# A change to a kernel

A Trainium2 kernel in raw Bass for eight cores. Each change is traced through the code before it is run; then its result is given, and at the end why.

## The inputs

From the reference program:

~~~python
D_MODEL = 1024
BATCH = 2
SEQ = 16384
DEPTH = 4
DEC_BATCH = 8
DEC_SEQ = 32
PAST_LEN = 4096
CHUNK = 64
D_MIX = D_MODEL
D_A = D_MIX // 2
N_A_HEADS = 4
A_HEAD_DIM = D_A // N_A_HEADS
GMLP_CHUNK = 128
D_B = D_MIX // 4
POOL_WINDOWS = (2, 4, 8, 16)
N_POOL_GROUPS = len(POOL_WINDOWS)
POOL_GROUP = D_B // N_POOL_GROUPS
POOL_HIST = max(POOL_WINDOWS) - 1
D_C = D_MIX - D_A - D_B
CONV_W = 3
CONV_HIST = CONV_W - 1
D_IN = 2 * D_A + D_B + 3 * D_C
D_FF = 11 * D_MODEL // 4
EPS = 1e-6
kernel_name = 'hybrid_stream_gmlp_pool_shortconv'
def setup_inputs(seed: int = 0) -> dict:
    key = jax.random.key(seed)
    ks = jax.random.split(key, 24)
    f32 = jnp.float32
    nrm = lambda k, s, sc: jax.random.normal(k, s, f32) * sc
    return {
        'x_prompt': nrm(ks[0], (BATCH, SEQ, D_MODEL), 1.0),
        'x_sample': nrm(ks[1], (DEC_BATCH, DEC_SEQ, D_MODEL), 1.0),
        'state_pool': nrm(ks[2], (DEPTH, DEC_BATCH, POOL_HIST, D_B), 1.0),
        'state_conv': nrm(ks[3], (DEPTH, DEC_BATCH, CONV_HIST, D_C), 1.0),
        'state_ffn_conv': nrm(ks[4], (DEPTH, DEC_BATCH, CONV_HIST, 2 * D_FF), 1.0),
        'norm1_g': 1.0 + nrm(ks[5], (DEPTH, D_MODEL), 0.02),
        'w_in': nrm(ks[6], (DEPTH, D_MODEL, D_IN), D_MODEL ** -0.5),
        'w_s': nrm(ks[7], (DEPTH, N_A_HEADS, GMLP_CHUNK, GMLP_CHUNK), 0.5 * GMLP_CHUNK ** -0.5),
        'b_s': 1.0 + nrm(ks[8], (DEPTH, N_A_HEADS, GMLP_CHUNK), 0.1),
        'w_pool': nrm(ks[9], (DEPTH, N_POOL_GROUPS, POOL_GROUP, POOL_GROUP), POOL_GROUP ** -0.5),
        'pool_scale': 1.0 + nrm(ks[10], (DEPTH, D_B), 0.1),
        'w_conv': nrm(ks[11], (DEPTH, CONV_W, D_C), CONV_W ** -0.5),
        'w_out': nrm(ks[12], (DEPTH, D_MIX, D_MODEL), D_MIX ** -0.5),
        'norm2_g': 1.0 + nrm(ks[13], (DEPTH, D_MODEL), 0.02),
        'w_up': nrm(ks[14], (DEPTH, D_MODEL, 2 * D_FF), D_MODEL ** -0.5),
        'w_fconv': nrm(ks[15], (DEPTH, CONV_W, 2 * D_FF), CONV_W ** -0.5),
        'b_fconv': nrm(ks[16], (DEPTH, 2 * D_FF), 0.02),
        'w_down': nrm(ks[17], (DEPTH, D_FF, D_MODEL), D_FF ** -0.5),
        'final_g': 1.0 + nrm(ks[18], (D_MODEL,), 0.02),
    }
~~~

## The kernel

This version passes the check below. Parts that the changes do not touch are left out, as marked.

~~~python
import numpy as np
import concourse.bass as bass
import concourse.mybir as mybir
from concourse.bass_utils import run_bass_kernel_spmd
F32 = mybir.dt.float32
BF16 = mybir.dt.bfloat16
F16 = mybir.dt.float16
ALU = mybir.AluOpType
AF = mybir.ActivationFunctionType
D = 1024
KC = 8
DEPTH = 4
DFF = 2816
NJ = 22
NCH = 44
# ... lines 16 to 19 left out
HALO = 384
# ... lines 21 to 31 left out
LC = SHIFT + GAP + SAMP
BSW = 128 + LC
# ... lines 34 to 38 left out
O_WF = O_WCV + DEPTH * 2 * 3
O_BF = O_WF + DEPTH * NCH * 3
# ... lines 41 to 46 left out
class Tile:
    def __init__(self, idx, tok0, T, cut, last, out=None):
# ... lines 49 to 62 left out
        self.first = idx == 0
        self.last = last
        self.nreal = T - (GAP + SAMP if last else 0)
        self.px = PX if last else 0
        self.xn = "x%d" % (idx % 2)
    def units(self, start, cut):
# ... lines 69 to 74 left out
def make_tiles():
    ts = [Tile(0, 0, 1024, (576, 640, 704, 704), False, out=(128, 256, 384, 384))]
    for i in range(1, 4):
        ts.append(Tile(i, 1024 + 896 * (i - 1), 896, (448,) * DEPTH, False))
    t0 = 1024 + 896 * 3
    ts.append(Tile(4, t0, NTOK - t0 + GAP + SAMP, (410,) * DEPTH, True))
    return ts
class Count:
    def __init__(self, step=1):
        self.handle, self.step, self.n, self.at, self.was = None, step, 0, {}, {}
    def inc(self, *key):
        self.n += self.step
        self.at[key] = self.n
        return self.handle, self.step
    def also(self, *key):
        self.at[key] = self.n
    def again(self, handle):
        self.handle, self.n, self.was, self.at = handle, 0, self.at, {}
class Queue:
# ... lines 94 to 96 left out
    def wait_ge(self, count, *key):
        if count.handle is None:
            return
        v = count.was[key]
        if self.seen.get(count, 0) < v:
            self.seen[count] = v
            self.e.wait_ge(count.handle, v)
# ... lines 104 to 106 left out
    def matmul(self, *a, **k):
        return self
    def activation(self, *a, **k):
        return self
# ... lines 111 to 122 left out
    def then_inc(self, *a):
        return self
# ... lines 125 to 127 left out
        self.at = at
# ... lines 129 to 134 left out
NP = NJ // 2
# ... lines 136 to 143 left out
def build():
    nc = bass.Bass("TRN2", target_bir_lowering=False)
    tiles = TILES
# ... lines 147 to 160 left out
    bs2_d = din("bs2", [128, DEPTH * BSW])
# ... lines 162 to 181 left out
    bs2 = sb("bs2_b", [128, DEPTH * BSW], BF16)
    wpool = sb("wpool_b", [128, DEPTH * 2, 128], BF16)
    ones_b = sb("ones_b", [128, 128], BF16)
# ... lines 185 to 220 left out
    T = TW
# ... lines 222 to 233 left out
    s_f = [[cv.skip([128, 2, FW], F32) for _ in range(NF)] for _ in range(2)]
# ... lines 235 to 239 left out
    hid_t = cv.view(s_hid)
    at = [0]
    u_b, P, A1, A2, acc, Q, d_b, hid, ycat = [Cols(b_, at) for b_ in (u_b, P, A1, A2, acc, Q, d_b, hid_t, ycat_t)]
    fscr = [[cv.view(s) for s in r] for r in s_f]
    nq = [cv.t[:, nqo + i * SQW:nqo + (i + 1) * SQW] for i in range(6)]
    ycf = ycat_t[:].rearrange("p a b -> p (a b)").bitcast(F32)
    TN = max(t.T - t.cut[l] for t in tiles for l in range(DEPTH))
    N3, N4 = 7, 6
    hflat = h[:].rearrange("p a b -> p (a b)").bitcast(BF16)
    yflat = ycat_t[:].rearrange("p a b -> p (a b)")
    f0 = s_f[0][0][0] // 2
    fflat = cv.t[:].bitcast(BF16)[:, f0:z0 // 2]
    assert (NP + N3) * TN <= KC * (2 + TMAX) and (2 * NP - N3) * TN <= z0 // 2 - f0
    yq0 = NP * TN // 2
    assert (yq0 + 2 * YQW) <= KC * TW // 2
    def blocks(flat, at_, k, n):
        return flat[:, at_ * TN:(at_ + k) * TN].rearrange("p (a b) -> p a b", a=k)[:, :, 0:n]
    def sums(name, n):
        if name == "T1":
            return [(a, b_ - a, blocks(yflat, a, b_ - a, n)) for a, b_ in T1_AT.values()]
        if name == "T2":
            return [(0, NP, blocks(hflat, 0, NP, n))]
        if name == "T3":
            return [(0, N3, blocks(hflat, NP, N3, n)), (N3, NP - N3, blocks(fflat, 0, NP - N3, n))]
        return [(0, N4, blocks(fflat, NP - N3, N4, n)), (N4, NP - N4, blocks(fflat, NP - N3 + N4, NP - N4, n))]
    zq = cv.t[:, z0 // 4:z0 // 4 + 2 * YQW]
    yq = [zq[:, i * YQW:(i + 1) * YQW] for i in range(2)] + [ycf[:, yq0 + i * YQW:yq0 + (i + 1) * YQW] for i in range(2)]
    xflat = xbuf[1][:].rearrange("p a b -> p (a b)")
    ioff = [0]
    def ix(n, dt=F32):
        o = ioff[0]
        ioff[0] += n if dt == F32 else (n + 1) // 2
        assert ioff[0] <= KC * T1
        return xflat[:, o:o + n] if dt == F32 else xflat[:, o:ioff[0]].bitcast(BF16)[:, 0:n]
    wsTf = ix(DEPTH * 4 * 128).rearrange("p (a b) -> p a b", a=DEPTH * 4)
    maskt = ix(128)
    wsCf = ix(DEPTH * 4 * LC).rearrange("p (a b) -> p a b", a=DEPTH * 4)
    maskC = ix(LC)
    bsf = ix(DEPTH * BSW)
    bsh = ix(DEPTH * BSW, BF16)
    bsr = ix(DEPTH * BSW)
    sffn = ix(DEPTH * NCH * 2).rearrange("p (a b) -> p a b", b=2)
    ftmp = ix(DEPTH * NCH).rearrange("p (a b) -> p a b", b=1)
    dum = sb("dum", [128, 1], F32)
    accb = sb("accb", [128, 3, SQW], BF16)
# ... lines 285 to 290 stand in the diff
        return xbuf[t.idx % 2]
    def block_id(ti, l, i):
        return BLOCKS * (DEPTH * ti + l) + i
    def block_src(i):
        l, b = i // BLOCKS % DEPTH, i % BLOCKS
        if b < B_V:
            return w_in_d[l, b]
        if b < B_U:
            return w_v_d[l, b - B_V]
        if b < B_G:
            return w_in_d[l, 3 + b - B_U]
        if b == B_G:
            return w_in_d[l, 5]
        if b < B_UP:
            return w_out_d[l, b - B_O]
        if b < B_DN:
            return w_up_d[l, b - B_UP]
        return w_dn_d[l, b - B_DN, :, 0:ring_cols(b)]
    def ring_cols(b):
        if b < B_DN or (b - B_DN) % 3 < 2:
            return SLOT
        return 12 * 128
    def quadrants(ti, l, g, s_):
        pa, pb = SLOT_PAIRS[s_]
        w = ringv(block_id(ti, l, B_DN + 3 * g + s_))
        return [w[:, q * (pb - pa) * 128:(q + 1) * (pb - pa) * 128] for q in range(4)]
    def ringv(i):
        return ring[:, i % NSLOT, 0:ring_cols(i % BLOCKS)]
    def in_range(t, l, gi, s):
        if gi == 0:
            return (t.F[l] if s == 2 else t.Q[l]), t.cin[l]
        return t.cin[l], t.T
    def chunks(t, l):
        return [(a, min(128, t.T - a)) for a in range(t.V[l], t.T, 128)]
    def pieces(q0, q1):
        out = []
        a = q0
        while a < q1:
            cs = a // 128 * 128
            out.append((cs, a, min(cs + 128, q1)))
            a = out[-1][2]
# ... lines 332 to 337 stand in the diff
        m = t.D[l] + (t.T - t.D[l]) // 2
        return [(t.D[l], m), (m, t.T)]
    def ffn_items(t, l):
        out = []
        u = ffn_units(t, l)
        fs = 0
        for j0, j1, us in ((0, NFRONT, (0,)), (0, NFRONT, (1,)), (NFRONT, NJ - NBACK, (2,)),
                           (NJ - NBACK, NJ, (0,)), (NJ - NBACK, NJ, (1,))):
            for j in range(j0, j1):
                w = halves(t, l) if us[0] == 2 else [u[us[0]]]
                out.append((j, us[0], w, fs // 2 % NF, fs % 2))
                fs += len(w)
        return out
    def norm_cols(n):
        ti, l, kind, gi = n
        t = tiles[ti]
        if kind == 2:
            return mix_units(t, l)[gi]
        if l == DEPTH:
            return ffn_units(t, DEPTH - 1)[gi]
        if n[:3] == (0, 0, 1):
            r = t.nranges(0, 0) + t.nranges(0, 1)
            return (r[0], r[2], r[1])[gi]
        (a, e_), = t.nranges(l, gi)
        return a, e_
    def norm_gain(n):
        ti, l, kind, gi = n
        return O_FG if l == DEPTH else (O_G1 if kind == 1 else O_G2) + l * KC
    def order(n):
        if n[2] == 1 and n[1] > 0 and n[3] == 0:
            return [m for m, gi in DN_DONE if gi == 0]
        return list(range(KC))
    summed = {}
    for t in tiles:
        for l in range(DEPTH):
            own = [(t.idx, l, 2, 0), (t.idx, l, 2, 1)]
            if l == DEPTH - 1 and not t.last:
                own += [(t.idx + 1, 0, 1, 0), (t.idx + 1, 0, 1, 1)]
            for n in own + [(t.idx, l + 1, 1, 0), (t.idx, l + 1, 1, 1)]:
                summed[n] = len(summed) % 3
    def s_by(S, g):
        return g_s if S == "S1" and g < 2 else v_s
    def after(t, l):
        return t.idx, l + 1, 1
    def left_over(t, l):
        if l:
# ... lines 384 to 390 stand in the diff
    x_in = [Count(16) for _ in range(4)]
    x_act, x_low, cst_in, wp_in, misc_out, v_out = [Count(16) for _ in range(6)]
# ... lines 393 to 399 stand in the diff
    for nm, cs in (("ring", ring_in), ("xin", x_in), ("ini", ini), ("yout", y_out)):
        for i, c_ in enumerate(cs):
            counts["%s%d" % (nm, i)] = c_
    def pe_program(pe):
# ... lines 404 to 412 stand in the diff
            ps_use[key] = b
            return b
        def weights(i):
            pe.wait_ge(ring_in[i % NSLOT], i)
            return ringv(i)
        def norm_sum(n):
            c0, c1 = norm_cols(n)
            b = bank(("sum",) + n, (a_rs,) + n)
            pe.wait_ge(v_init, "ones")
            if n[:3] == (0, 0, 1):
                src = hid_t if n[3] == 0 else ycat_t
                off = norm_cols((0, 0, 1, 1))[1] - norm_cols((0, 0, 1, 1))[0] if n[3] == 2 else 0
                for k in range(KC):
                    pe.wait_ge(*((v_sq,) if n[3] == 0 and k % 2 else (a_sq,)), *n, k)
                    ins = pe.e.matmul(ps[:, b, 0:c1 - c0], ones_b[:], src[:, k, off:off + c1 - c0], start=k == 0, stop=k == KC - 1)
            else:
                pe.wait_ge(*((g_sq,) if n[1:3] == (0, 1) else (v_sq,)), *n, "sum")
                ins = pe.e.matmul(ps[:, b, 0:c1 - c0], ones_b[:], accb[:, summed[n], 0:c1 - c0], start=True, stop=True)
            ins.then_inc(*s_sum.inc(*n))
        def features(i, j, t, l, c0, c1, key, freed, done, gi, first=False):
            wv = weights(i).rearrange("p (t k m) -> p t k m", t=2, k=KC)
            b = bank(key, freed)
            n = (t.idx, l, 1, gi)
            for k in range(KC):
                pe.wait_ge(v_h, *n, k if first and not (t.last and gi) else "all")
                ins = pe.e.matmul(ps[:, b, 0:c1 - c0], wv[:, j, k, :], h[:, k, 2 + c0:2 + c1], start=k == 0, stop=k == KC - 1)
            ins.then_inc(*done)
        def v_chunk(t, l, c_):
            t0, L = c_
            i = block_id(t.idx, l, B_V)
            w0 = weights(i).rearrange("p (k m) -> p k m", k=4)
            w1 = weights(i + 1).rearrange("p (k m) -> p k m", k=4)
            key = (t.idx, l, "v", t0 // 128)
            b = bank(key, (a_in,) + key)
            if t.idx == 0 and l == 0 and t0 < 96:
                pe.wait_ge(v_h, 0, 0, 1, 2, "all")
            pe.wait_ge(v_h, t.idx, l, 1, 0, "all")
            if t0 + L > t.cin[l]:
                pe.wait_ge(v_h, t.idx, l, 1, 1, "all")
            for k in range(KC):
                ins = pe.e.matmul(ps[0:L, b, :], h[:, k, 2 + t0:2 + t0 + L], (w0, w1)[k // 4][:, k % 4, :], start=k == 0, stop=k == KC - 1)
            ins.then_inc(*s_in.inc(*key))
        def mixer(t, l):
            ti = t.idx
            T = t.T
            for gi in range(2):
                if gi == 1:
                    for c_ in chunks(t, l):
                        if c_[0] + c_[1] <= t.cin[l]:
                            v_chunk(t, l, c_)
                for x_, (s, j) in enumerate(IN_ORDER):
                    if gi == 0 and x_ == 2:
                        for n in left_over(t, l):
                            norm_sum(n)
                    if gi == 0 and x_ == 5 and not left_over(t, l):
                        norm_sum((0, 0, 1, 2))
                        norm_sum((0, 0, 1, 1))
                    c0, c1 = in_range(t, l, gi, s)
                    key = (ti, l, gi, s, j)
                    freed = (v_q, ti, l, gi, j) if s == 1 else (a_in,) + key
                    features(block_id(ti, l, s), j, t, l, c0, c1, key, freed, s_in.inc(*key), gi, x_ == 0)
            for c_ in chunks(t, l):
# ... lines 475 to 480 stand in the diff
                    features(block_id(ti, l, B_U + m // 2), m % 2, t, l, c0, c1, key, (a_in,) + key, s_in.inc(*key), 1)
# ... lines 482 to 489 stand in the diff
                    i = 0
                    while i < len(pcs):
                        cs, a, e_ = pcs[i]
                        if cs + 128 > T:
                            pe.e.matmul(ps[:, b, a - q0:e_ - q0], ones_b[r0:r0 + 2, :], bs2[r0:r0 + 2, o_ + 128:o_ + 128 + LC],
                                        start=first_m, stop=False)
                            i += 1
                        elif a > cs or e_ < cs + 128:
                            pe.e.matmul(ps[:, b, a - q0:e_ - q0], ones_b[r0:r0 + 2, :], bs2[r0:r0 + 2, o_ + a - cs:o_ + e_ - cs],
                                        start=first_m, stop=False)
                            i += 1
                        else:
                            j_ = i
                            while j_ < len(pcs) and pcs[j_][0] + 128 <= min(T, q1):
                                j_ += 1
                            nchk = j_ - i
                            rhs = bs2[r0:r0 + 2, o_:o_ + 128]
                            bo = ps[:, b, a - q0:a - q0 + 128 * nchk]
                            if nchk > 1:
                                rhs = rhs.rearrange("p (c q) -> p c q", c=1).broadcast_to([2, nchk, 128])
                                bo = bo.rearrange("p (c q) -> p c q", c=nchk)
                            pe.e.matmul(bo, ones_b[r0:r0 + 2, :], rhs, start=first_m, stop=False)
                            i = j_
# ... lines 513 to 518 stand in the diff
                        if cs + 128 > T:
                            L, wm = T - cs, wsC
# ... lines 521 to 527 stand in the diff
                             s_mix.inc(ti, l, gi, 6 + j), 1)
                for j in range(2):
                    b = bank((ti, l, "p", gi, j), (a_mix, ti, l, gi, j))
                    pe.wait_ge(wp_in, "wp")
                    pe.wait_ge(v_d, ti, l, j)
                    pe.e.matmul(ps[:, b, 0:q1 - q0], wpool[:, l * 2 + j, :], d_b[:, j, q0:q1], start=True, stop=True).then_inc(
                        *s_mix.inc(ti, l, gi, 4 + j))
                if gi == 1:
                    norm_sum((ti, l, 2, 0))
                for m in range(KC):
                    wv = weights(block_id(ti, l, B_O + m // 2)).rearrange("p (t k m) -> p t k m", t=2, k=KC)
                    b = bank((ti, l, "o", m, gi), (v_x, ti, l, 2, m, gi))
                    for x_, k in enumerate((0, 1, 2, 3, 6, 7, 4, 5)):
                        if 4 <= k < 6:
                            pe.wait_ge(a_mix, ti, l, gi, k - 4)
                        else:
                            pe.wait_ge(v_mix, ti, l, gi, k)
                        ins = pe.e.matmul(ps[:, b, 0:q1 - q0], wv[:, m % 2, k, :], ycat[:, k, q0:q1], start=x_ == 0, stop=x_ == KC - 1)
                    ins.then_inc(*s_out.inc(ti, l, m, gi))
        def ffn(t, l):
            ti = t.idx
            for x_, (j, u, us, fi, fh) in enumerate(ffn_items(t, l)):
                wv = weights(block_id(ti, l, B_UP + j)).rearrange("p (k t m) -> p k t m", k=KC, t=2)
                n = us[0][1] - us[0][0]
                if u == 2 and turn[0] % 2:
                    turn[0] += 1
                for t_ in range(2):
                    for hf, (a, e_) in enumerate(us):
                        b = bank((ti, l, "up", j, u, t_, hf), (v_up, ti, l, j, u, t_))
                        if not t.first:
                            pe.wait_ge(a_hist, ti, l, "h")
                        for k in range(KC):
                            pe.wait_ge(v_h, ti, l, 2, min(u, 1), k if x_ == 0 and t_ == 0 else "all")
                            ins = pe.e.matmul(ps[:, b, 0:n + 2], wv[:, k, t_, :], h[:, k, a:e_ + 2], start=k == 0, stop=k == KC - 1)
                    ins.then_inc(*s_up.inc(ti, l, j, u, t_))
                if x_ == 0:
                    norm_sum((ti, l, 2, 1))
            units = ffn_units(t, l)
            nu = t.T - t.cut[l]
            ahead = l == DEPTH - 1 and not t.last
            def gate_of(k, gi):
                pe.wait_ge(g_gate, ti, l, k, 2 if NFRONT <= k < NJ - NBACK else gi)
            def product(name, g, pa=0, pb=NP):
                n = nu
                A, S, T_ = {"P1": (0, None, None), "P2": (1, None, None), "P3": (1, "S4", None), "P4": (3, None, "T4"),
                            "P5": (2, "S1", "T1"), "P6": (0, "S2", "T2"), "P7": (2, "S3", "T3")}[name]
# ... lines 574 to 577 left out
                key = (ti, l, b_name, g)
                if fresh:
                    freed = {"dA": (v_x, ti, l, 1, 2 * g + 1, 1), "dB": (v_x, ti, l, 1, 2 * g, 0), "dC": (v_x, ti, l, 1, 2 * g, 1)}
                    ps_at[key] = bank(key, freed[b_name])
                b = ps_at[key]
# ... lines 583 to 585 left out
                for p in range(pa, pb):
# ... lines 587 to 592 left out
                    if T_:
                        i_ = [x for x, (a, k, _) in enumerate(sums(T_, n)) if a <= p < a + k][0]
# ... lines 595 to 597 left out
                    else:
                        k, gi = {"P1": (p, 1), "P2": (NP + p, 1), "P3": (NP + p, 0)}[name]
                        gate_of(k, gi)
                        rhs = hid[:, k, units[gi][0]:units[gi][1]]
                    ins = pe.e.matmul(ps[:, b, 0:n], w, rhs, start=fresh and p == 0, stop=p == NP - 1,
                                      skip_group_check=name in before)
                    if name == "P4" and p in (3, 7):
                        ins.then_inc(*s_dn.inc(ti, l, name, g, p // 4))
                if pb == NP:
                    ins.then_inc(*s_dn.inc(ti, l, name, g))
                    s_dn.also(ti, l, name, g, 2)
            def plain(m, gi):
                b = bank((ti, l, "d", m, gi), (v_x, ti, l, 1, m, gi))
                c0, c1 = units[gi]
                for k in range(NJ):
# ... lines 613 to 615 left out
                    ins = pe.e.matmul(ps[:, b, 0:c1 - c0], w[:, (c % 16) * 128:(c % 16 + 1) * 128], hid[:, k, c0:c1],
                                      start=k == 0, stop=k == NJ - 1)
                ins.then_inc(*s_dn.inc(ti, l, m, gi))
# ... lines 619 to 661 left out
    def act_program(act):
        turn = [0]
        holder = {}
        def copy(out, in_, done, func=AF.Copy, **kw):
            return act.e.activation(out=out, in_=in_, func=func, **kw).then_inc(*done)
        def rs(n):
# ... lines 668 to 671 left out
            copy(r, ps[:, ps_use.get(("sum",) + n, 0), 0:c1 - c0], a_rs.inc(*n, "ln"), AF.Ln, bias=C(O_EPS), scale=1.0 / D)
            act.wait_ge(a_rs, *n, "ln")
            copy(r, r, a_rs.inc(*n), AF.Exp, scale=-0.5)
        def square(n, p, src):
# ... lines 676 to 682 left out
            else:
                turn[0] += 1
                slot = 2 + turn[0] % (4 if n[2] == 2 else 2)
            own = (n[2], slot)
            if own in holder:
                act.wait_ge(*holder[own])
            holder[own] = ((g_sq,) + n + (p,)) if 0 < p < KC - 2 else (by,) + n + ("sum",)
            ps_use[("sq",) + n + (p,)] = slot
            act.wait_ge(*src)
            copy(bufs[slot][:, 0:c1 - c0], xap(t)[:, k, c0:c1], a_sq.inc(*n, p), AF.Square)
        def direct(n, buf, off, ks, src):
            c0, c1 = norm_cols(n)
            for k in ks:
                act.wait_ge(*src(k))
                copy(buf[:, k, off:off + c1 - c0], xap(tiles[0])[:, k, c0:c1], a_sq.inc(*n, k), AF.Square)
        def v_chunk(t, l, c_):
            t0, L = c_
            ci = t0 // 128
            key = (t.idx, l, "v", ci)
            b = ps_use.get(key, 0)
            act.wait_ge(s_in, *key)
            if t.last and L < 128:
                copy(vt[0:L, ci, :], ps[0:L, b, :], a_in.inc(*key, "vt"))
                if l:
                    act.wait_ge(v_out, l - 1)
                copy(vf[0:L, :], ps[0:L, b, :], a_in.inc(*key))
            else:
                copy(vt[0:L, ci, :], ps[0:L, b, :], a_in.inc(*key))
        def mixer(t, l):
# ... lines 712 to 717 left out
            else:
                act.wait_ge(v_init, "hist")
                act.wait_ge(s_sum, 0, 0, 1, 0)
            if ti:
                act.wait_ge(a_hist, ti - 1, l, "p")
            copy(P[:, :, F:F + 16], phist[:, l, :, :], a_hist.inc(ti, l, "P"))
            if not t.first:
                copy(h[:, :, 0:2], hhist[:, l, :, :], a_hist.inc(ti, l, "h"))
            for gi in range(2):
# ... lines 727 to 730 left out
                for x_, (s, j) in enumerate(IN_ORDER):
                    if gi == 0 and x_ == 2:
                        for n in left_over(t, l):
                            rs(n)
                        copy(Q[:, :, Q0:Q0 + 2], qhist[:, l, :, :], a_hist.inc(ti, l, "Q"))
                    if gi == 0 and x_ == 3 and not left_over(t, l):
                        direct((0, 0, 1, 2), ycat_t, norm_cols((0, 0, 1, 1))[1] - norm_cols((0, 0, 1, 1))[0], range(KC),
                               lambda k: (x_low, "x"))
                        direct((0, 0, 1, 1), ycat_t, 0, range(KC), lambda k: (x_in[1], 0, 1))
                    if gi == 0 and x_ == 5 and not left_over(t, l):
                        rs((0, 0, 1, 2))
                        rs((0, 0, 1, 1))
                    c0, c1 = in_range(t, l, gi, s)
                    key = (ti, l, gi, s, j)
                    b = ps_use.get(key, 0)
                    if s == 0:
                        act.wait_ge(s_in, *key)
                        copy(acc[:, j, c0:c1], ps[:, b, 0:c1 - c0], a_in.inc(*key))
                    elif s == 2:
                        act.wait_ge(s_in, *key)
                        if t.last and gi == 1:
                            copy(P[:, j, 16 + c0:16 + s0], ps[:, b, 0:s0 - c0], a_in.inc(*key, "p"))
                            copy(P[:, j, 16 + PX + s0:16 + PX + c1], ps[:, b, s0 - c0:c1 - c0], a_in.inc(*key))
                        else:
                            copy(P[:, j, 16 + c0:16 + c1], ps[:, b, 0:c1 - c0], a_in.inc(*key))
            if t.last:
                act.wait_ge(ini[6], "i")
                act.wait_ge(ini[7], "i")
                act.wait_ge(a_in, ti, l, 1, 2, 1)
                copy(P[:, :, s0 + PX:s0 + PX + 16], pso[:, l, 1, :, :], a_hist.inc(ti, l, "Ps"))
                act.wait_ge(v_q, ti, l, 1, 1)
                copy(Q[:, :, s0:s0 + 2], qso[:, l, 1, :, :], a_hist.inc(ti, l, "Qs"))
                act.wait_ge(a_hist, ti, l, "Qs")
            act.wait_ge(a_hist, ti, l, "Q")
            for j in range(2):
                act.wait_ge(v_q, ti, l, 1, j)
                copy(acc[:, j, M:T], Q[:, j, 2 + M:2 + T], a_conv.inc(ti, l, j), AF.Identity, scale=C(O_WCV + (l * 2 + j) * 3 + 2))
            if not t.last:
                copy(qhist[:, l, :, :], Q[:, :, T:T + 2], a_hist.inc(ti, l, "q"))
            else:
                e0 = TAIL0 - t.tok0
                copy(qso[:, l, 0, :, :], Q[:, :, e0:e0 + 2], a_hist.inc(ti, l, "q0"))
                copy(qso[:, l, 1, :, :], Q[:, :, T:T + 2], a_hist.inc(ti, l, "q"))
            act.wait_ge(a_in, ti, l, 1, 2, 1)
            if not t.last:
                copy(phist[:, l, :, :], P[:, :, T:T + 16], a_hist.inc(ti, l, "p"))
            else:
                act.wait_ge(a_hist, ti, l, "Ps")
                copy(pso[:, l, 0, :, :], P[:, :, e0:e0 + 16], a_hist.inc(ti, l, "p0"))
                copy(pso[:, l, 1, :, :], P[:, :, T + PX:T + PX + 16], a_hist.inc(ti, l, "p"))
            for c_ in chunks(t, l):
# ... lines 782 to 792 stand in the diff
                    copy(ycat[:, 4 + j, q0:q1], ps[:, ps_use.get((ti, l, "p", gi, j), 0), 0:q1 - q0], a_mix.inc(ti, l, gi, j),
                         AF.Identity, scale=C(O_PSC + l * 2 + j))
                if gi == 1:
# ... lines 796 to 801 stand in the diff
            ahead = [((ti + 1, 0, 1, i), k) for i in range(2) for k in range(KC)] if l == DEPTH - 1 and not t.last else []
            held = {}
            def silu(x_):
                j, u, us, fi, fh = items[x_]
                n = us[0][1] - us[0][0]
                buf = fscr[0][fi][:, fh:fh + len(us), 0:n]
                act.wait_ge(v_up, ti, l, j, u, 0)
                if t.last and u:
                    act.wait_ge(g_fix, l, j, u, 0)
                copy(buf, buf, a_gate.inc(ti, l, j, u), AF.Silu)
            for x_, (j, u, us, fi, fh) in enumerate(items):
                np_ = len(us)
                n = us[0][1] - us[0][0]
                if j == NFRONT and not t.last:
                    act.wait_ge(v_h, ti, l, 2, 1, "all")
                    copy(hhist[:, l, :, :], h[:, :, T:T + 2], a_hist.inc(ti, l, "keep"))
                for hf in range(np_):
                    if (fi, fh + hf) in held:
                        act.wait_ge(g_gate, *held[fi, fh + hf])
                    held[fi, fh + hf] = (ti, l, j, u)
                for t_ in range(2):
                    c = t_ * NJ + j
                    b = ps_use.get((ti, l, "up", j, u, t_, 0), 0)
                    act.wait_ge(s_up, ti, l, j, u, t_)
                    if t.last and u:
                        p1 = T - us[-1][0] + 2
                        w_ = T - (TAIL0 - t.tok0)
                        sv = ps[:, b + np_ - 1, p1 - 2 * w_:p1].rearrange("p (s w) -> p s w", w=w_)[:, :, w_ - 2:w_]
                        copy(upst[:, l, c, :, :], sv, a_up.inc(ti, l, j, u, t_, "state"))
                    copy(fscr[t_][fi][:, fh:fh + np_, 0:n], ps[:, b:b + np_, 2:n + 2], a_up.inc(ti, l, j, u, t_), AF.Identity,
                         bias=C(O_BF + l * NCH + c), scale=C(O_WF + (l * NCH + c) * 3 + 2))
                if x_ == 0:
                    rs((ti, l, 2, 1))
                else:
                    silu(x_ - 1)
                if u == 2 and ahead:
                    n_, k = ahead.pop(0)
                    square(n_, k, (x_in[(ti + 1) % 2 * 2 + n_[3]], ti + 1, n_[3]))
            silu(len(items) - 1)
            act.e.activation(out=dum[:], in_=C(O_EPS), func=AF.Ln).then_inc(*a_gate.inc(ti, l, "table"))
            ahead = l == DEPTH - 1 and not t.last
            if ahead:
                rs((ti + 1, 0, 1, 0))
                rs((ti + 1, 0, 1, 1))
            if t.last:
# ... lines 847 to 863 left out
    def dve_program(dve):
# ... lines 865 to 868 left out
        def scale(n, ka, kb):
# ... lines 870 to 872 left out
            dve.wait_ge(a_rs, *n)
# ... lines 874 to 879 left out
            if kb == KC and n[1] < DEPTH:
                if t.last and c1 == t.T:
# ... lines 882 to 886 left out
        def tail(n):
            c0, c1 = norm_cols(n)
            bufs = nq if n[2] == 2 else yq
            p6, p7, p0 = [bufs[ps_use.get(("sq",) + n + (k,), 0)][:, 0:c1 - c0] for k in (6, 7, 0)]
            dve.wait_ge(a_sq, *n, 7)
# ... lines 892 to 895 left out
        def prep():
# ... lines 897 to 899 left out
            tt(wsT[:], wsTf, maskt.rearrange("p (a b) -> p a b", a=1).broadcast_to([128, nm, 128]), ALU.mult, v_prep.inc("ws"))
            tt(wsC[:], wsCf[0:LC], maskC[0:LC].rearrange("p (a b) -> p a b", a=1).broadcast_to([LC, nm, LC]), ALU.mult,
               v_prep.inc("wc"))
            dve.e.tensor_copy(out=bsh, in_=bsf).then_inc(*v_prep.inc("bh"))
            dve.wait_ge(v_prep, "bh")
            tt(bsr, bsf, bsh, ALU.subtract, v_prep.inc("br"))
            dve.wait_ge(v_prep, "br")
            dve.e.tensor_scalar(out=bsf, in0=bsh, scalar1=C(O_M01), scalar2=None, op0=ALU.mult).then_inc(*v_prep.inc("bm"))
            dve.wait_ge(v_prep, "bm")
            stt(bs2[:], bsr, C(O_M01 + 1), bsf, ALU.mult, ALU.add, v_prep.inc("mix"))
        def prep2():
# ... lines 911 to 913 left out
            tt(fix[:], sffn, wf[:, :, 0:1].broadcast_to([128, nn, 2]), ALU.mult, v_prep.inc("f0"))
            tt(ftmp, sffn[:, :, 1:2], wf[:, :, 1:2], ALU.mult, v_prep.inc("f1"))
            dve.wait_ge(v_prep, "f1")
            tt(fix[:, :, 0:1], fix[:, :, 0:1], ftmp, ALU.add, v_prep.inc("fix"))
        def add(t, l, kind, m, gi, c0, c1, src):
            x = xap(t)
            dve.wait_ge(s_out if kind == 2 else s_dn, t.idx, l, m, gi)
            b = ps_use.get((t.idx, l, src, m, gi), 0)
            tt(x[:, m, c0:c1], ps[:, b, 0:c1 - c0], x[:, m, c0:c1], ALU.add, v_x.inc(t.idx, l, kind, m, gi))
        def mixer(t, l):
# ... lines 924 to 926 left out
            units = mix_units(t, l)
            for gi in range(2):
# ... lines 929 to 934 left out
                if gi == 1 and t.first and l < 2:
                    (prep, prep2)[l]()
                c0, c1 = in_range(t, l, gi, 1)
                for j in range(2):
                    dve.wait_ge(s_in, ti, l, gi, 1, j)
                    dve.wait_ge(a_in, ti, l, gi, 0, j)
                    tt(Q[:, j, 2 + c0:2 + c1], ps[:, ps_use.get((ti, l, gi, 1, j), 0), 0:c1 - c0], acc[:, j, c0:c1], ALU.mult,
                       v_q.inc(ti, l, gi, j))
            for j in range(2):
                wc = O_WCV + (l * 2 + j) * 3
                dve.wait_ge(v_q, ti, l, 1, j)
                dve.wait_ge(a_conv, ti, l, j)
# ... lines 947 to 950 left out
            dve.wait_ge(a_hist, ti, l, "q")
            for j in range(2):
                for half in range(2):
                    src = A1 if half == 0 else A2
                    p0, p1 = half * 64, half * 64 + 64
                    for x_, (a, e_, o) in enumerate([(M, s0, 0), (s0, T, PX)] if t.last else [(M, T, 0)]):
                        stt(d_b[p0:p1, j, a:e_], src[p0:p1, j, 16 + o + a:16 + o + e_], cst[p0:p1, O_INVW + j:O_INVW + j + 1],
                            P[p0:p1, j, 16 + o + a:16 + o + e_], ALU.mult, ALU.subtract, v_d.inc(ti, l, j, half, x_))
                    if t.first:
                        a0 = 16 + HALO
                        dve.wait_ge(v_d, ti, l, j, half, 0)
                        tt(src[p0:p1, j, a0:a0 + 16], src[p0:p1, j, a0:a0 + 16],
                           cst[p0:p1, O_INVC + 16 * j:O_INVC + 16 * j + 16], ALU.mult, v_d.inc(ti, l, j, half, "cnt"))
                        dve.wait_ge(v_d, ti, l, j, half, "cnt")
                        tt(d_b[p0:p1, j, HALO:HALO + 16], src[p0:p1, j, a0:a0 + 16], P[p0:p1, j, a0:a0 + 16], ALU.subtract,
                           v_d.inc(ti, l, j, half, "own"))
                v_d.also(ti, l, j)
            for gi, (q0, q1) in enumerate(units):
                n = q1 - q0
                for hd in range(4):
                    dve.wait_ge(s_mix, ti, l, gi, hd)
                    dve.wait_ge(a_in, ti, l, "u", hd, gi)
                    tt(ycat[:, hd, q0:q1], ps[:, ps_use.get((ti, l, "mix", gi, hd), 0), 0:n], u_b[:, hd, q0:q1], ALU.mult,
                       v_mix.inc(ti, l, gi, hd))
                if t.last:
                    dve.wait_ge(v_out, l)
                for j in range(2):
                    dve.wait_ge(s_mix, ti, l, gi, 6 + j)
                    dve.wait_ge(v_conv, ti, l, j)
                    tt(ycat[:, 6 + j, q0:q1], ps[:, ps_use.get((ti, l, "g", gi, j), 0), 0:n], acc[:, j, q0:q1], ALU.mult,
# ... lines 981 to 983 left out
                for m in range(KC):
                    add(t, l, 2, m, gi, q0, q1, "o")
# ... lines 986 to 988 left out
        def ffn(t, l):
            ti, T = t.idx, t.T
            units = ffn_units(t, l)
            nu = T - t.cut[l]
            B12, B11 = [hid_t[:, 0:NP, c0 - t.base:c1 - t.base] for c0, c1 in units]
            B22, B21 = [hid_t[:, NP:NJ, c0 - t.base:c1 - t.base] for c0, c1 in units]
            def gates_of(k, gi):
                dve.wait_ge(g_gate, ti, l, k, 2 if NFRONT <= k < NJ - NBACK else gi)
            for x_, (j, u, us, fi, fh) in enumerate(ffn_items(t, l)):
                np_ = len(us)
                n = us[0][1] - us[0][0]
                for t_ in range(2):
                    c = t_ * NJ + j
                    wo = O_WF + (l * NCH + c) * 3
                    b = ps_use.get((ti, l, "up", j, u, t_, 0), 0)
                    buf = fscr[t_][fi][:, fh:fh + np_, 0:n]
                    dve.wait_ge(a_up, ti, l, j, u, t_)
                    stt(buf, ps[:, b:b + np_, 1:n + 1], C(wo + 1), buf, ALU.mult, ALU.add, v_up.inc(ti, l, j, u, t_, 1))
                    dve.wait_ge(v_up, ti, l, j, u, t_, 1)
                    stt(buf, ps[:, b:b + np_, 0:n], C(wo), buf, ALU.mult, ALU.add, v_up.inc(ti, l, j, u, t_))
# ... lines 1009 to 1018 left out
            ahead = l == DEPTH - 1 and not t.last
# ... lines 1020 to 1039 left out
            def part(name, g, m, gi, bank_of, before=None):
# ... lines 1041 to 1043 left out
                c0, c1 = units[gi]
                b = ps_use.get((ti, l, bank_of, g), 0)
# ... lines 1046 to 1048 left out
                tt(x[:, m, c0:c1], ps[:, b, 0:c1 - c0], x[:, m, c0:c1], ALU.add, done)
# ... lines 1050 to 1067 left out
            if not t.last:
                dve.wait_ge(a_hist, ti, l, "keep")
# ... lines 1070 to 1107 left out
            add(t, l, 1, 6, 0, units[0][0], units[0][1], "d")
# ... lines 1109 to 1111 left out
            add(t, l, 1, 7, 0, units[0][0], units[0][1], "d")
# ... lines 1113 to 1117 left out
            if t.first and l < DEPTH - 1 and t.V[l + 1] < HALO:
                a0 = t.V[l + 1]
                dve.wait_ge(v_x, ti, l, 1, 5, 0)
                dve.wait_ge(a_sq, *after(t, l), 0, KC - 1)
# ... lines 1122 to 1126 left out
            if ahead:
                scale((ti + 1, 0, 1, 1), 0, KC)
                add(t, l, 1, 6, 1, units[1][0], units[1][1], "d")
                add(t, l, 1, 7, 1, units[1][0], units[1][1], "d")
                tail(after(t, l) + (0,))
            else:
                scale(after(t, l) + (0,), 0, 4)
                add(t, l, 1, 6, 1, units[1][0], units[1][1], "d")
                scale(after(t, l) + (0,), 4, KC)
                add(t, l, 1, 7, 1, units[1][0], units[1][1], "d")
            tail(after(t, l) + (1,))
        dve.e.memset(phist[:], 0.0).then_inc(*v_init.inc("p"))
        dve.e.memset(qhist[:], 0.0).then_inc(*v_init.inc("q"))
        dve.e.memset(hhist[:], 0.0).then_inc(*v_init.inc("hist"))
        dve.e.memset(ones_b[:], 1.0).then_inc(*v_init.inc("ones"))
# ... lines 1142 to 1154 left out
    def pool_program(pool):
# ... lines 1156 to 1163 left out
        def sum_square(n, k):
            if 0 < k < KC - 2:
                c0, c1 = norm_cols(n)
                bufs = nq if n[2] == 2 else yq
                s_, p = [bufs[ps_use.get(("sq",) + n + (i,), 0)][:, 0:c1 - c0] for i in (k, 0)]
                pool.wait_ge(a_sq, *n, k)
# ... lines 1170 to 1172 left out
        def tail(n):
            c0, c1 = norm_cols(n)
            p6, p7, p0 = [yq[ps_use.get(("sq",) + n + (k,), 0)][:, 0:c1 - c0] for k in (6, 7, 0)]
            pool.wait_ge(a_sq, *n, 7)
# ... lines 1177 to 1179 left out
        def mixer(t, l):
# ... lines 1181 to 1184 left out
            pool.wait_ge(a_hist, ti, l, "P")
            pool.wait_ge(a_in, ti, l, 1, 2, 1)
            if t.last:
                pool.wait_ge(a_hist, ti, l, "Ps")
# ... lines 1189 to 1199 left out
            for gi in range(2):
                if gi == 1:
                    refill(block_id(ti, l, B_G), (s_mix, ti, l, 1, 7))
# ... lines 1203 to 1206 left out
        def ffn(t, l):
            ti, T = t.idx, t.T
            items = ffn_items(t, l)
            ahead = [((ti + 1, 0, 1, i), k) for i in range(2) for k in range(KC)] if l == DEPTH - 1 and not t.last else []
            def gate(x_):
# ... lines 1212 to 1214 left out
                pool.wait_ge(a_gate, ti, l, j, u)
                pool.wait_ge(v_up, ti, l, j, u, 1)
                if t.last and u:
# ... lines 1218 to 1226 left out
            for x_, (j, u, us, fi, fh) in enumerate(items):
# ... lines 1228 to 1234 left out
                if t.last and u:
                    a0 = T - SAMP - us[-1][0]
                    pool.wait_ge(v_prep, "fix")
# ... lines 1238 to 1275 left out
    def sp_program(sp):
        stored = [0]
        def store(dst, src):
            i = stored[0]
            stored[0] += 1
            sp.e.dma_start(out=dst, in_=src).then_inc(*y_out[i % 4].inc(i // 4))
        def stores(n):
# ... lines 1283 to 1285 left out
            a, e_ = max(c0, HALO if t.first else 0), min(c1, t.nreal)
            o0 = t.tok0 + a - HALO
            step = 2 if t.last and n[3] == 1 else KC
            for k in range(0, KC, step):
                sp.wait_ge(v_h, *n, k + step - 1)
                store(yT_d[:, k:k + step, o0:o0 + e_ - a], x[:, k:k + step, a:e_])
# ... lines 1292 to 1297 left out
        def load_x(t):
            stored_all()
            if t.idx == 1:
                sp.wait_ge(v_prep, "fix")
# ... lines 1302 to 1313 left out
        for i, (dst, src) in enumerate([
                (wsTf, wsT_d), (maskt, mask_d), (wsCf[0:LC], wsC_d), (maskC[0:LC], maskC_d), (bsf, bs2_d), (sffn, sffn_d),
                (pso[:, :, 1, :, :], spool_d), (qso[:, :, 1, :, :], sconv_d)]):
            sp.e.dma_start(out=dst, in_=src).then_inc(*ini[i].inc("i"))
        for t in tiles:
            at[0] = t.base
            for l in range(DEPTH):
                if l == 0 and t.idx:
                    stores((t.idx - 1, DEPTH, 1, 1))
                if l == 2 and not t.last:
                    load_x(tiles[t.idx + 1])
                if t.last:
                    L = t.T % 128
                    sp.wait_ge(a_in, t.idx, l, "v", t.T // 128)
                    sp.e.dma_start(out=o_v[:, l, :], in_=vf[L - SAMP:L, :]).then_inc(*v_out.inc(l))
# ... lines 1329 to 1331 left out
        sp.wait_ge(a_hist, tl, DEPTH - 1, "p")
        sp.wait_ge(a_up, tl, DEPTH - 1, NJ - 1, 1, 1)
# ... lines 1334 to 1342 left out
    with ExitStack() as es:
        for nm, c_ in counts.items():
            c_.again(es.enter_context(nc.semaphore(nm)))
        block = es.enter_context(nc.Block())
        @block.sync
        def _(e):
            sp_program(Queue(e))
        @block.gpsimd
        def _(e):
            pool_program(Queue(e))
        @block.tensor
        def _(e):
            pe_program(Queue(e))
        @block.scalar
        def _(e):
            act_program(Queue(e))
        @block.vector
        def _(e):
# ... lines 1361 to 1367 left out
def prep_shared(inp):
# ... lines 1369 to 1407 left out
    bsl = np.zeros((128, DEPTH, BSW), np.float32)
    for hd in range(4):
        for r in range(2):
            p = 32 * hd + r
            bsl[p, :, 0:128] = bs[:, hd]
            bsl[p, :, 128:128 + SHIFT] = bs[:, hd, 0:SHIFT]
            bsl[p, :, 128 + s0:] = bs[:, hd, 0:SAMP]
    sh["bs2"] = bsl.reshape(128, DEPTH * BSW)
# ... lines 1416 to 1446 left out
def run(inp):
# ... lines 1448 to 1459 left out
    for c in range(8):
# ... lines 1461 to 1475 left out
        in_maps.append(m)
# ... lines 1477 to 1505 left out
~~~

## The check

Each version is built for the chip and then run in the instruction-level simulator with its race detector on. The run must end, and the outputs must be finite and agree with the reference within bounds. A version can fail by a data race, a semaphore race, a deadlock, NaN or inf, wrong values, a read of memory that it has not written, or a refusal by the build. The simulator fills memory that was never written with NaN and refuses most reads of bytes that still belong to an earlier tile. The race detector takes semaphore waits and drains, with what follows from them, as order. Queue order serves between TensorE's matmuls and transposes, except in the row-tile case below; on another engine it does not order a compute instruction's write after an earlier compute instruction's read, whatever the distance. It also counts as data races, when nothing orders them, two engines on one PSUM bank and 32-partition quadrant, reads included; two matmuls from different row tiles of one tiling mode into one bank and quadrant; and two Pool instructions in which different Q7 cores both read or both write the same 16 partitions, the cores being counted from each operand's start partition. A wait on an engine's compute instruction covers its earlier compute instructions. Most reads of SBUF or PSUM bytes last written under another tensor's name are refused, padding included.

## Change 1, to the kernel above

~~~diff
--- before.py
+++ after.py
@@ -285,6 +285,7 @@
     vf = ycf[0:LC, KC * TW // 2 - 512:KC * TW // 2]
     ps = nc.alloc_psum_tensor("ps", [128, 8, 512], F32)
     ps_use = {}
+    ps_before = {}
     def C(off, n=1):
         return cst[:, off:off + n]
     def xap(t):
@@ -332,6 +333,8 @@
         return out
     def mix_units(t, l):
         return [(t.M[l], t.cut[l]), (t.cut[l], t.T)]
+    def filled(t, gi):
+        return not t.first and not (t.last and gi)
     def ffn_units(t, l):
         return [(t.D[l], t.cut[l]), (t.cut[l], t.T)]
     def halves(t, l):
@@ -384,7 +387,7 @@
             return [(t.idx, l, 1, 1)]
         return [] if t.first else [(t.idx - 1, DEPTH, 1, 0), (t.idx - 1, DEPTH, 1, 1)]
     s_in, s_mix, s_out, s_sum, s_up, s_dn = [Count() for _ in range(6)]
-    a_hist, a_in, a_conv, a_mix, a_sq, a_rs, a_up, a_gate = [Count() for _ in range(8)]
+    a_hist, a_in, a_conv, a_mix, a_sq, a_rs, a_up, a_gate, a_fill = [Count() for _ in range(9)]
     v_init, v_prep, v_q, v_conv, v_d, v_mix, v_x, v_sq, v_h, v_up, v_t, v_s = [Count() for _ in range(12)]
     g_box, g_sq, g_fix, g_gate, g_s = [Count() for _ in range(5)]
     ring_in = [Count(16) for _ in range(NSLOT)]
@@ -393,7 +396,7 @@
     ini = [Count(16) for _ in range(8)]
     y_out = [Count(16) for _ in range(4)]
     counts = dict(s_in=s_in, s_mix=s_mix, s_out=s_out, s_sum=s_sum, s_up=s_up, s_dn=s_dn, a_hist=a_hist, a_in=a_in,
-                  a_conv=a_conv, a_mix=a_mix, a_sq=a_sq, a_rs=a_rs, a_up=a_up, a_gate=a_gate, v_init=v_init,
+                  a_conv=a_conv, a_mix=a_mix, a_sq=a_sq, a_rs=a_rs, a_up=a_up, a_gate=a_gate, a_fill=a_fill, v_init=v_init,
                   v_prep=v_prep, v_q=v_q, v_conv=v_conv, v_d=v_d, v_mix=v_mix, v_x=v_x, v_sq=v_sq, v_h=v_h, v_up=v_up, v_t=v_t,
                   v_s=v_s, g_s=g_s, g_box=g_box, g_sq=g_sq, g_fix=g_fix, g_gate=g_gate, x_act=x_act, x_low=x_low, cst_in=cst_in,
                   wp_in=wp_in, misc_out=misc_out, v_out=v_out)
@@ -404,9 +407,13 @@
         turn = [0]
         holder = {}
         ps_at = {}
+        kept = []
         def bank(key, freed):
+            if turn[0] % 8 in kept:
+                turn[0] += 1
             b = turn[0] % 8
             turn[0] += 1
+            ps_before[key] = holder.get(b)
             if b in holder:
                 pe.wait_ge(*holder[b])
             holder[b] = freed
@@ -475,6 +482,15 @@
                 if c_[0] + c_[1] > t.cin[l]:
                     v_chunk(t, l, c_)
             units = mix_units(t, l)
+            if filled(t, 0):
+                last = 1 if filled(t, 1) else 0
+                bb = bank((ti, l, "bias"), (a_fill, ti, l, last, 3))
+                kept.append(bb)
+                pe.wait_ge(v_prep, "mix")
+                for hd in range(4):
+                    ins = pe.e.matmul(ps[:, bb, 128 * hd:128 * hd + 128], ones_b[32 * hd:32 * hd + 2, :],
+                                      bs2[32 * hd:32 * hd + 2, l * BSW:l * BSW + 128], start=True, stop=True)
+                ins.then_inc(*s_mix.inc(ti, l, "bias"))
             for m in range(4):
                 for gi, (c0, c1) in enumerate(units):
                     key = (ti, l, "u", m, gi)
@@ -482,8 +498,11 @@
             for gi, (q0, q1) in enumerate(units):
                 pcs = pieces(q0, q1)
                 banks = [bank((ti, l, "mix", gi, hd), (v_mix, ti, l, gi, hd)) for hd in range(4)]
+                fill = filled(t, gi)
+                if fill and (gi or not filled(t, 1)):
+                    kept.clear()
                 pe.wait_ge(v_prep, "mix")
-                for hd in range(4):
+                for hd in range(0 if fill else 4):
                     r0, o_ = 32 * hd, l * BSW
                     b = banks[hd]
                     first_m = True
@@ -513,6 +532,8 @@
                         first_m = False
                 for hd in range(4):
                     b = banks[hd]
+                    if fill:
+                        pe.wait_ge(a_fill, ti, l, gi, hd)
                     for pi, (cs, a, e_) in enumerate(pcs):
                         ci = cs // 128
                         pe.wait_ge(a_in, ti, l, "v", ci)
@@ -521,7 +542,8 @@
                         else:
                             L, wm = 128, wsT
                         ins = pe.e.matmul(ps[:, b, a - q0:e_ - q0], vt[0:L, ci, hd * 128:(hd + 1) * 128],
-                                          wm[0:L, l * 4 + hd, a - cs:e_ - cs], start=False, stop=pi == len(pcs) - 1)
+                                          wm[0:L, l * 4 + hd, a - cs:e_ - cs], start=False, stop=pi == len(pcs) - 1,
+                                          skip_group_check=fill)
                     ins.then_inc(*s_mix.inc(ti, l, gi, hd))
                 for j in range(2):
                     features(block_id(ti, l, B_G), j, t, l, q0, q1, (ti, l, "g", gi, j), (v_mix, ti, l, gi, 6 + j),
@@ -782,11 +804,33 @@
                 if c_[0] + c_[1] > t.cin[l]:
                     v_chunk(t, l, c_)
             units = mix_units(t, l)
+            def fill(gi, hd):
+                key = (ti, l, "mix", gi, hd)
+                b, bb = ps_use.get(key, 0), ps_use.get((ti, l, "bias"), 0)
+                q0, q1 = units[gi]
+                if ps_before.get(key):
+                    act.wait_ge(*ps_before[key])
+                act.wait_ge(s_mix, ti, l, "bias")
+                i0, i1 = -(-q0 // 128) * 128, q1 // 128 * 128
+                src = ps[:, bb, 128 * hd:128 * hd + 128]
+                nc_ = (i1 - i0) // 128
+                if q0 < i0:
+                    act.e.activation(out=ps[:, b, 0:i0 - q0], in_=src[:, 128 - (i0 - q0):128], func=AF.Copy).then_inc(
+                        *a_fill.inc(ti, l, gi, hd))
+                if i1 < q1:
+                    act.e.activation(out=ps[:, b, i1 - q0:q1 - q0], in_=src[:, 0:q1 - i1], func=AF.Copy).then_inc(
+                        *a_fill.inc(ti, l, gi, hd))
+                act.e.activation(out=ps[:, b, i0 - q0:i1 - q0].rearrange("p (c q) -> p c q", c=nc_),
+                                 in_=src.rearrange("p (c q) -> p c q", c=1).broadcast_to([128, nc_, 128]), func=AF.Copy).then_inc(
+                    *a_fill.inc(ti, l, gi, hd))
             for m in range(4):
                 for gi, (c0, c1) in enumerate(units):
                     key = (ti, l, "u", m, gi)
                     act.wait_ge(s_in, *key)
                     copy(u_b[:, m, c0:c1], ps[:, ps_use.get(key, 0), 0:c1 - c0], a_in.inc(*key))
+                    if filled(t, 0) and m >= 2 and (m, gi) != (3, 1):
+                        for hd in {(2, 1): [0], (3, 0): [1, 2, 3]}.get((m, gi), []):
+                            fill(0, hd)
             for gi, (q0, q1) in enumerate(units):
                 for j in range(2):
                     act.wait_ge(s_mix, ti, l, gi, 4 + j)
@@ -796,6 +840,8 @@
                     rs((ti, l, 2, 0))
                 for m in range(KC):
                     square((ti, l, 2, gi), m, (v_x, ti, l, 2, m, gi))
+                    if gi == 0 and m >= 4 and filled(t, 1):
+                        fill(1, m - 4)
         def ffn(t, l):
             ti, T = t.idx, t.T
             items = ffn_items(t, l)
~~~

### Trace

1. The diff, in order:
- `ps_before = {}`: a host dict.
- `filled(t, gi)`: true for tiles 1 to 3 in both units, and for tile 4 in unit 0.
- `a_fill`: a new ScalarE count, added to `counts`.
- `bank`: skips a bank in `kept` and records the earlier holder in `ps_before`.
- PE `mixer`: a new bank `bb` holds four bias matmuls at columns 0, 128, 256, 384; it increments `s_mix` under "bias".
- PE mix units: `kept.clear()`, the bias loop becomes `range(0 if fill else 4)`, a wait on `a_fill`, and `skip_group_check=fill`.
- ACT `mixer`: `fill(gi, hd)` copies PSUM bank `bb` into the mix bank; its calls sit after `u` copies and after squares.

2. Widths. `product` writes `ps[:, b, 0:n]` with n = `nu` = T - cut while its rhs may be unit 0 or unit 1 of `hid`, so both ffn units must be equally wide. Tile 1 gives 448 and 448. Tile 4 with cut 410 and D = 0 gives T = 820 and 410 each. Tile 0 agrees as `out=(128, ...)` with cut 576: 448 and 448. Mix units start at M, which cannot exceed D, so M = 0 in the filled tiles and their mix units have the same widths. The lines that set M are left out.

3. Banks in tile 1, with `bb` = X. The eight `u` features take X+1 to X+7, then X is skipped and the eighth takes X+1. Mix unit 0 takes X+2 to X+5, whose holders are `u` (0,1), (1,0), (1,1), (2,0). Next `g` takes X+6 and X+7, `p` takes X+1 and X+2, and `o` takes X+3 to X+7, X+1, X+2, X+3. Mix unit 1 takes X+4 to X+7, held by `o` m = 1 to 4. `kept.clear()` comes after `banks` is formed, so the next bank, for `g` of unit 1, is X, and its holder is `(a_fill, ti, l, 1, 3)`, the last read of `bb`. The bank bookkeeping closes.

4. Do matmuls with `start=False` add onto ScalarE's data? The Trainium skill's PSUM page says that ScalarE writes leave the written bits alone, and that a matmul without the first flag adds where the bit is set and overwrites where it is clear. The earlier users of each mix bank, `u` or `o`, began with `start=k == 0` and wrote columns 0 to 447 (0 to 409 in tile 4) on 128 partitions. Those are exactly the columns of the mix unit, so every bit is set and the bias is kept. A narrower earlier user would have lost it; steps 2 and 3 exclude one for these widths.

5. The fill shapes. Unit 0 of tile 1: q0 = 0, q1 = 448, i0 = 0, i1 = 384, `nc_` = 3; one copy of 64 columns and one of 3 x 128. Unit 1: q0 = 448, q1 = 896, i0 = 512, i1 = 896; a head of 64 columns from source columns 64 to 127, then 3 x 128. Tile 4 unit 0: i1 = 384, a tail of 26 columns. All are fp32 PSUM to PSUM on ScalarE, which may read and write PSUM. Each fill increments `a_fill` twice, and `at[key]` keeps the last value, so the PE wait covers both copies.

6. Can the fills deadlock or race with the banks' old readers? `fill(0, 0)` follows the copy of `u` (2,1); its holder is `a_in` for `u` (0,1), already issued on ACT. `fill(0, 1..3)` follows `u` (3,0), and its holders end at (2,0). `fill(1, 0..3)` follows squares m = 4 to 7 and waits `v_x` for m = 1 to 4 of unit 0, which DVE reaches through `s_out` of unit 0, before PE asks for unit 1. All also wait `s_mix` "bias", which PE issues before the `u` features. No cycle. `act.wait_ge(*ps_before[key])` orders the fill after the reader, and that reader followed the earlier matmuls.

7. The bias matmuls themselves. For hd = 0 to 3 the code is
`ins = pe.e.matmul(ps[:, bb, 128 * hd:128 * hd + 128], ones_b[32 * hd:32 * hd + 2, :], bs2[32 * hd:32 * hd + 2, ...], start=True, stop=True)`.
The operands start at partitions 0, 32, 64 and 96 with two rows each. The skill's TensorE page says that the row of the tile position follows from where `lhsT` and `rhs` start in SBUF. Two rows at 32 or at 96 can only sit in a 32-row tile, so hd = 1 and hd = 3, at the least, are two row tiles of one mode.

8. Do the disjoint columns save them? All four outputs lie in bank `bb`: 4 x 128 fp32 = 512 columns = 2 KiB, one bank, over all 128 partitions, hence all four quadrants. The PSUM page warns that different row tiles may not access one bank at the same time, and that two such writes into one bank and quadrant raise the collision; it guards by bank and quadrant, not by address. The check counts exactly this pair as a race and withholds queue order across row tiles.

9. Does anything order hd = 0 before hd = 1? Inside the loop there is no `wait_ge` and no increment; only the last matmul has `ins.then_inc(*s_mix.inc(ti, l, "bias"))`. `pe.wait_ge(v_prep, "mix")` stands once, before the loop. Nothing separates the four.

10. How did the earlier code avoid it? There the same row slices were used with `r0, o_ = 32 * hd, l * BSW` and `b = banks[hd]`: each row tile wrote its own bank, and repeated pieces of one head stayed in one row tile. The following `wsT` matmul uses 128 rows, a different mode. Packing four heads into one bank is what is new.

11. The clearing by each `start=True` in `bb` is harmless alone: each matmul covers its columns once and nothing adds there. `bs2` and `ones_b` rows are written before: `pe.wait_ge(v_prep, "mix")` covers `bs2`, and `ones_b` was waited for by every earlier `norm_sum`. Only the order among the four row tiles is missing.

12. Weighing. The written-bit risk closes by equal widths, the bank rotation by `kept` and `ps_before`, and the waits form no cycle. The four unordered bias matmuls from row tiles 0, 32, 64 and 96 into one bank occur at tile 1, layer 0 on every schedule. The forecast is a data race reported by the detector there.

Verdict before the run: it fails with a data race (chance of passing: 5 in 100).

### Result

The version failed with a data race.

~~~text
PsumBankConflict: PSUM bank conflict (core 0): PE WRITE(ps) and the earlier PE WRITE(ps) both use PSUM bank 0, partitions 0-31, and nothing orders them: the earlier instruction is PE instruction #5975 and engine PE is only synchronized with PE instructions through #5918. PSUM collision: two Tensor Engine matmuls from different row tiles (stationary operands at SBUF partitions 0 and 32, tiling mode 32x128) write the same PSUM bank quadrant (partitions 0-127 and 0-127) without ordering. The PE array runs different row tiles of one tiling mode concurrently; on trn2 this is NRT error 1004 (PSUM_COLLISION) at 4 or more fp32 columns per matmul and silently wrong sums at 1-2 columns.
Prior Instruction I-12766 :  PE Matmult out=[dt.float32@ps_set:[[4096, 128], [1, 128]]] in=[dt.bfloat16@bs2_b_set:[[720, 2], [1, 128]], dt.bfloat16@ones_b_set:[[128, 2], [1, 128]]] start_tensor_calc=True stop_tensor_calc=True tile_size=(32, 128) tile_position=(0, 0) 
Current Instruction I-12767 :  PE Matmult out=[dt.float32@ps_set+128:[[4096, 128], [1, 128]]] in=[dt.bfloat16@bs2_b_set+23040:[[720, 2], [1, 128]], dt.bfloat16@ones_b_set+4096:[[128, 2], [1, 128]]] start_tensor_calc=True stop_tensor_calc=True tile_size=(32, 128) tile_position=(32, 0) 
~~~

## Trying a fix

Steps 7 to 9 found this: I-12766 at row tile 0 and I-12767 at row tile 32 are the `hd` = 0 and `hd` = 1 bias matmuls in bank 0. Each needs a semaphore wait on the one before, which keeps the packed bank.

~~~diff
--- before.py
+++ after.py
@@ -489,7 +489,10 @@
                 pe.wait_ge(v_prep, "mix")
                 for hd in range(4):
+                    if hd:
+                        pe.wait_ge(s_mix, ti, l, "bias", hd - 1)
                     ins = pe.e.matmul(ps[:, bb, 128 * hd:128 * hd + 128], ones_b[32 * hd:32 * hd + 2, :],
                                       bs2[32 * hd:32 * hd + 2, l * BSW:l * BSW + 128], start=True, stop=True)
-                ins.then_inc(*s_mix.inc(ti, l, "bias"))
+                    ins.then_inc(*s_mix.inc(ti, l, "bias", hd))
+                s_mix.also(ti, l, "bias")
             for m in range(4):
                 for gi, (c0, c1) in enumerate(units):
~~~

Each bias matmul increments `s_mix` and the next waits for it, so no two row tiles share the bank unordered. `also` gives the "bias" key the fourth count, which ScalarE's fills wait for. The three extra counts per layer enter `at` for every user alike, and each PE wait names an increment already issued, so no cycle arises. The remaining risk is a fault in the fills or written bits that this race hid; steps 3 to 6 speak against it. Chance of passing: 85 in 100.

The patched version passed the check.

The run confirms that the chained waits end the race and that the fills and kept written bits pass with it; the patched version was not run on a chip. The patch cures the fault and keeps the packed bank. It gives up the overlap of the four bias matmuls: each after the first now waits for the one before.

## Why change 1 failed

The deciding rule, from the check and the PSUM page alike, is that two row tiles of one mode may not write one bank and quadrant unordered; disjoint columns do not help, and queue order does not serve there. Before the change, `b = banks[hd]` gave each row tile its own bank.

The fault is not only the simulator's: the PSUM page reports error 1004 at 4 or more columns per matmul, and these write 128.

The trace in hindsight. The forecast of the trace was right, and steps 7 to 9 decided it. Step 2 rested on the left-out lines that set M, and inferred M = 0 from the unit widths. The patched version keeps the skipped bank, the `start=False` accumulation onto ScalarE's data, the fill waits and the places of the fills, so its pass shows that the check accepts them; the message itself settles only the row-tile pair.

To carry over. When small matmuls whose operands start at different 32-partition offsets are gathered into one PSUM bank, check that a semaphore wait or a drain orders any two of them that come from different row tiles of one tiling mode and share a quadrant of that bank, since disjoint columns and TensorE queue order do not separate them.
